# A change to a kernel

A Trainium2 kernel in raw Bass. Each change is traced through the code before it is run; then its result is given, and at the end why.

## The inputs

From the reference program:

~~~python
D_MODEL = 1024
BATCH = 1
SEQ = 256
DEPTH = 2
CHUNK = 64
N_MIXERS = 2
N_A_LAYERS = (DEPTH + 1) // 2
N_B_LAYERS = DEPTH // 2
EPS = 1e-6
RET_HEADS = 4
RET_QK_DIM = D_MODEL // RET_HEADS
RET_V_DIM = 2 * RET_QK_DIM
RET_V_WIDTH = RET_HEADS * RET_V_DIM
RET_IN_WIDTH = 2 * D_MODEL + 2 * RET_V_WIDTH
ROPE_BASE = 10000.0
SGU_BLOCK = 128
SGU_GROUPS = 8
SGU_FFN = 6 * D_MODEL
SGU_HALF = SGU_FFN // 2
SGU_GROUP_DIM = SGU_HALF // SGU_GROUPS
PEER_HEADS = 8
PEER_NKEYS = 128
PEER_EXPERTS = PEER_NKEYS * PEER_NKEYS
PEER_KEY_DIM = 256
PEER_HALF = PEER_KEY_DIM // 2
PEER_TOPK = 16
PEER_TOKEN_BLOCK = 128
DEPTH_2 = 1
MEM_LEN = 256
ATT_WIDTH = D_MODEL // 2
HEAD_DIM = 64
N_ATT_HEADS = ATT_WIDTH // HEAD_DIM
CONV_WIDTH = D_MODEL - ATT_WIDTH
CONV_K = 3
DILATED_PATTERNS = ((128, 1), (512, 4), (2048, 16))
N_MEM_HEADS = 4
MEM_HEAD_DIM = D_MODEL // N_MEM_HEADS
D_FF = 4 * D_MODEL
NORM_EPS = 1e-6
NEG_INF = -1e30
IN_COLS = 3 * ATT_WIDTH + 3 * CONV_WIDTH
def setup_inputs(seed=0):
    out = dict(first_inputs(seed))
    for name, value in second_inputs(seed + 1).items():
        if name != "x":
            out[name + "_2"] = value
    return out
def setup_inputs(seed=0):
    import zlib
    import numpy as np
    out = dict(_drawn_inputs(seed))
    spreads = {}
    factors = {'sgu_b_in': 4.619,
     'sgu_ln_g': 4.043,
     'sgu_ln_b': 7.774,
     'g_mix_2': 3.757,
     'g_attn_out_2': 8.0,
     'g_conv_out_2': 8.0,
     'g_xattn_2': 8.0,
     'g_mem_2': 8.0,
     'g_mlp_2': 4.993,
     'g_final_2': 2.736}
    for name, (base, spread) in spreads.items():
        noise = np.random.default_rng([zlib.crc32(name.encode()), seed]).standard_normal(out[name].shape)
        drawn = base * np.exp(spread * noise) if base else spread * noise
        out[name] = __import__('jax').numpy.asarray(drawn.astype(out[name].dtype))
    for name, factor in factors.items():
        out[name] = (out[name] * factor).astype(out[name].dtype)
    return out
~~~

## The kernel

This version passes the check below. Parts that the changes do not touch are left out, as marked.

~~~python
import collections
from contextlib import ExitStack
import numpy as np
import concourse.bass as bass
from concourse import mybir
F32 = mybir.dt.float32
F32R = mybir.dt.float32r
BF16 = mybir.dt.bfloat16
I32 = mybir.dt.int32
U32 = mybir.dt.uint32
ALU = mybir.AluOpType
ACT = mybir.ActivationFunctionType
AX_X = mybir.AxisListType.X
P = 128
D = 1024
S = 256
TT = S // P
KD = D // P
EPS = 1e-6
CHUNK = 64
RET_HEADS = 4
# ... lines 22 to 32 left out
HEADS = 8
HD = 64
MEM_HEADS = 4
NEG = -1e30
LOWEST = -3.0e38
R = 4
RH = 4
BN = 512
BK = 4
ROW_SLOTS = 8
DOTS = 16
# ... lines 44 to 50 stand in the diff
EXIT_AT = 170
# ... lines 52 to 63 left out
def matrices(w):
    out = [(("ret_in",), w["ret_w_in"][0], 8, range(12)), (("ret_out",), w["ret_w_out"][0], 16, range(2)),
# ... lines 66 to 69 left out
            (("mem_kv",), w["w_kv_mem_2"], 8, range(4)), (("w_in",), w["w_in_2"], 8, (2, 0, 1, 4, 5, 3)),
            (("w_out",), w["w_out_2"], 8, range(2)), (("q_mem",), w["w_q_mem_2"], 8, range(2)),
            (("o_mem",), w["w_o_mem_2"], 8, range(2)), (("up",), w["w_up_2"], 8, range(8)),
# ... lines 73 to 80 stand in the diff
    for l in range(2):
# ... lines 82 to 97 left out
def ada_places():
    place, before, held = [], [], {}
# ... lines 100 to 107 left out
def numbered(names):
    return {name: i for i, name in enumerate(names)}
def sums_in_order():
    out = [("ret_in", c) for c in range(12)] + [("ret_y", h) for h in range(RET_HEADS)] + [("ret_out", c) for c in range(2)]
# ... lines 112 to 119 stand in the diff
    return numbered(out)
def small_in_order():
    def turned(n):
        return [("hT", n, t, g) for t, g in (sorted(ALL, key=lambda p: p[1]) if n in BY_HALVES else ALL)]
# ... lines 124 to 126 left out
    for l in range(2):
        out += turned(1 + 2 * l)
        out += [("scores", l, c, t) for c in range(4) for t in range(TT)]
        if l == 1:
            out += mods(11) + turned(6)
# ... lines 132 to 141 stand in the diff
    return numbered(out)
def two_blocks(nc, w, out):
# ... lines 144 to 162 stand in the diff
    paired = {i for l in range(2) for i in range(query_first[l], query_first[l] + 10)} | set(range(kv_first, kv_first + 10))
# ... lines 164 to 167 left out
    with ExitStack() as ctx:
# ... lines 169 to 175 left out
        ring = sb("ring", [P, R, BK, BN])
# ... lines 177 to 185 left out
        ident = sb("ident", [P, P])
# ... lines 187 to 190 left out
        ms = sb("ms", [P, TT])
        eps = sb("eps", [P, 2])
        root = sb("root", [P, TT])
        rstd = sb("rstd", [P, TT])
        hp = [sb("head_even", [P, 8]), sb("head_odd", [P, 8])]
        hs = hp[0]
        col = sb("col", [P, 65])
        def at(name, offset, *shape, dt=F32):
            assert offset + int(np.prod(shape)) <= ARENA, name
            return nc.alloc_sbuf_tensor_at(name, [P, *shape], dt, offset=arena_base + 4 * offset)[:]
        hT_high, hT_low = at("hT_high", 0, KD, S, dt=F32R), at("hT_low", 2048, KD, S, dt=F32R)
        hT = (hT_high, hT_low)
# ... lines 203 to 239 left out
        b_h = at("b_h", 4096, TT, D)
        b_qT, b_kT, b_v = at("b_qT", 4096, 4, S), at("b_kT", 5120, 4, S), at("b_v", 6144, TT, 512)
# ... lines 242 to 250 stand in the diff
        f_t, f_out = at("f_t", 20480, 2, 4, S), at("f_out", 20480, TT, D)
        part, ss_last = ms, hp[1][:, 0:TT]
        final_gain, mix_gain, x_gain, f_gain, out_gain = gain[:, 0, :], mod[:, 1, 1, :], gain[:, 1, :], gain[:, 0, :], gain[:, 1, :]
        pair = [ctx.enter_context(nc.psum_tensor(f"pair{i}", [P, 2, 512], F32)) for i in range(3)]
        small = [ctx.enter_context(nc.psum_tensor(f"small{i}", [P, 512], F32)) for i in range(2)]
        w_in = [sem(f"w_in{i}") for i in range(R)]
        w_high, w_low = sem("w_high"), sem("w_low")
        t_high = sem("t_high")
        w_used = sem("w_used")
        sum_ready = sem("sum_ready")
        sum_taken = [sem(f"sum_taken{i}") for i in range(3)]
        small_ready = sem("small_ready")
# ... lines 263 to 270 left out
        first_in = [sem(f"first_in{k}") for k in range(KD)]
# ... lines 272 to 287 left out
        mem_in, hyb_in = sem("mem_in"), sem("hyb_in")
        sq_ready, cms_ready, croot_ready, mcv_ready = sem("sq_ready"), sem("cms_ready"), sem("croot_ready"), sem("mcv_ready")
        smax_ready, e_ready, p_ready = sem("smax_ready"), sem("e_ready"), sem("p_ready")
        arow_ready = sem("arow_ready")
        relu_ready, a_ready, a_low = sem("relu_ready"), sem("a_ready"), sem("a_low")
        out_ready, out_done = sem("out_ready"), sem("out_done")
        dve_step, act_step, pool_step = sem("dve_step"), sem("act_step"), sem("pool_step")
# ... lines 295 to 297 left out
            def did(ins, signal=step, value=None):
                if signal is step:
                    count[0] += 1
                    value = count[0]
                ins.then_inc(signal, 1)
                pending[signal.name] = (signal, value)
            def settle():
                for signal, value in pending.values():
                    eng.wait_ge(signal, value)
                pending.clear()
# ... lines 308 to 314 left out
        def block_after(mat, n):
            return min(mat_ends[mat + (n,)][0] + 2, limit - 1)
        def taken_sum(name):
            i = SUM[name]
            return sum_taken[i % 3], i // 3 + 1
        def taken_small(name):
            i = SMALL[name]
            return small_taken[i % 2], i // 2 + 1
        def sum_of(name):
            return pair[SUM[name] % 3]
        def small_of(name):
            return small[SMALL[name] % 2]
# ... lines 327 to 376 left out
        bc = lambda ap, shape: ap.broadcast_to(shape)
        @block.sync
        def _(sp):
            sp.dma_start(col[:], w["cols"]).then_inc(c_in, 16)
# ... lines 381 to 384 left out
            sp.dma_start(ident[:], w["ident"]).then_inc(cst_in, 16)
            for i in range(limit):
                if i >= R:
                    wait_block_free(sp, i - R)
                sp.dma_start(ring[:, i % R], blocks[i]).then_inc(w_in[i % R], 16)
# ... lines 390 to 398 left out
        def _(pool):
            def load_gain(dst, row, signal):
                pool.dma_start(dst, bc(row.rearrange("(a d) -> a d", a=1), [P, D])).then_inc(signal, 16)
            def gathers(l):
                for s in range(TT * PICKS):
                    if s % TOPK == 0:
                        pool.wait_ge(idx_ready, l * UNITS + s // TOPK + 1)
                    if s == OPEN_AT:
                        pool.wait_ge(small_ready, SMALL[("scores", l, 3, TT - 1)] + 1)
                        if l == 0:
                            pool.dma_start(s_wsT, w["ws_turned"]).then_inc(ws_in, 16)
# ... lines 410 to 416 stand in the diff
                        load_gain(final_gain, w["norm_final"], gain_in[0])
                    if SLOT_BEFORE[l][s] is not None:
# ... lines 419 to 423 left out
            def convolution():
# ... lines 425 to 437 left out
                pool.wait_ge(*taken_sum(("w_in", 3)))
# ... lines 439 to 464 left out
            pool.dma_start(s_vbias, bc(w["sgu_b_in"][0:1, HALF:2 * HALF], [P, HALF])).then_inc(sgu_in, 16)
            pool.dma_start(s_bs.rearrange("p g i -> p (g i)"), bc(w["sgu_b_s"].rearrange("a g i -> a (g i)"), [P, GROUPS * P])).then_inc(sgu_in, 16)
            modulation_rows(range(8, 9))
            pool.dma_start(s_lng, bc(w["sgu_ln_g"], [P, HALF])).then_inc(ln_in, 16)
            pool.dma_start(s_lnb, bc(w["sgu_ln_b"], [P, HALF])).then_inc(ln_in, 16)
# ... lines 470 to 472 left out
            pool.dma_start(m_row_gain, bc(w["g_mem_2"].rearrange("(a d) -> a d", a=1), [P, D])).then_inc(mem_gain_in, 16)
# ... lines 474 to 482 left out
        def _(pe):
            def open_sum(name):
                i = SUM[name]
                if i >= 3:
                    pe.wait_ge(sum_taken[i % 3], i // 3)
            def open_small(name):
                i = SMALL[name]
                if i >= 2:
                    pe.wait_ge(small_taken[i % 2], i // 2)
            def split(i):
                pe.wait_ge(w_low, i + 1)
                return ring_high[:, high_at[i]], ring_low[:, i % R]
# ... lines 495 to 501 stand in the diff
                    for j, (a, b) in enumerate(((a_high, high), (a_high, low), (a_low, high))):
                        mm = nc.tensor.matmul(acc[:, t, :], a, b[:, k, :], start=(first and k == 0 and j == 0),
                                              stop=(last and k == BK - 1 and j == 2))
                return mm
            def rows_product(name, mat, n, lhs, kt, before=None, apart=0):
                open_sum(name)
                order = k_order(mat, kt)
                end = len(order) - 1
                def tile(step, t):
                    return tile_product(sum_of(name), mat, n, step, order[step], lhs, t, step == 0, step == end)
                for step in range(len(order) - apart):
                    if before:
                        before(order[step])
                    for t in range(TT):
                        mm = tile(step, t)
                    mm.then_inc(sum_ready if step == end else w_used, 1)
                for t in range(TT if apart else 0):
                    for step in range(len(order) - apart, len(order)):
                        if before and t == 0:
                            before(order[step])
                        mm = tile(step, t)
                        if t == TT - 1:
                            mm.then_inc(sum_ready if step == end else w_used, 1)
                    if t == 0:
                        mm.then_inc(half_ready, 1)
# ... lines 527 to 564 left out
            def turn_group(n, h, t, g):
                pe.wait_ge(h_ready, h_count(n, t, g))
                name = ("hT", n, t, g)
                open_small(name)
                for k in range(4):
                    mm = nc.tensor.transpose(small_of(name)[:, k * P:(k + 1) * P],
                                             h[:, t, (4 * g + k) * P:(4 * g + k + 1) * P], ident[:])
                mm.then_inc(small_ready, 1)
            def turn_rows(n, h, tiles=range(TT)):
                if TT - 1 in tiles:
                    keep_running(("hT", n, tiles[0], 0), FILL.get(n, 0))
# ... lines 576 to 692 left out
                            first_tile(5, ("w_in", 2), ("w_in",), 2, step)
# ... lines 694 to 740 left out
            def sgu():
# ... lines 742 to 752 left out
                def mix(b):
# ... lines 754 to 761 left out
                    mm.then_inc(small_ready, 1)
                def mix_next(kb):
# ... lines 764 to 766 left out
                    pe.wait_ge(us_done, 2 * kb + 2)
# ... lines 768 to 771 left out
            def softmax_turned(tag, h, blocks_of):
                name = (tag + "T", h)
                open_small(name)
                for q, src in enumerate(blocks_of):
                    mm = nc.tensor.transpose(small_of(name)[:, q * P:(q + 1) * P], src, ident[:])
                mm.then_inc(small_ready, 1)
# ... lines 778 to 848 stand in the diff
                    open_sum(name)
                    acc = sum_of(name)
                    for t in range(TT):
                        for e in range(2):
                            mm = nc.tensor.matmul(acc[:, t, 0:S], n_qT[:, 2 * h + e, t * P:(t + 1) * P],
# ... lines 854 to 860 stand in the diff
                    name = ("matto", h)
                    open_small(name)
                    for e in range(2):
                        for m in range(2):
                            mm = nc.tensor.matmul(small_of(name)[:, e * S:(e + 1) * S],
                                                  m_v[:, m, h * S + e * P:h * S + (e + 1) * P], n_pT[:, h % 2, m, :],
                                                  start=(m == 0), stop=(m == 1))
                    mm.then_inc(small_ready, 1)
                def later_heads(kb):
# ... lines 870 to 875 left out
                    for h in (2, 3):
                        pe.wait_ge(*taken_small(("matto", h)))
                columns_product(("q_mem", 0), ("q_mem",), 0, hT, before=parts_of_hT(7), during=turn_late(7, b_h))
                pe.wait_ge(*taken_sum(("q_mem", 0)))
# ... lines 880 to 884 left out
                pe.wait_ge(*taken_sum(("q_mem", 1)))
# ... lines 886 to 889 left out
                for h in range(2):
                    pe.wait_ge(*taken_small(("matto", h)))
                rows_product(("o_mem", 0), ("o_mem",), 0, n_oT, KD, later_heads)
                def first_half(kb):
                    if kb == 1:
                        for t in range(TT):
                            turn_group(8, b_h, t, 0)
# ... lines 897 to 915 left out
        def _(dve):
# ... lines 917 to 920 left out
            def lows(upto):
                while split_blocks[0] <= upto:
                    i = split_blocks[0]
                    dve.wait_ge(w_high, i + 1)
                    did(V.tensor_tensor(ring_low[:, i % R], ring[:, i % R], ring_high[:, high_at[i]].bitcast(F32), ALU.subtract),
                        w_low, i + 1)
                    split_blocks[0] += 1
            lowered = [0]
            def low_of(dst, high, full, name=None, signal=(dve_step, None)):
                lowered[0] += 1
                dve.wait_ge(t_high, lowered[0])
                did(V.tensor_tensor(dst, full, high.bitcast(F32), ALU.subtract), *(taken_small(name) if name else signal))
# ... lines 933 to 1313 left out
            def sgu():
# ... lines 1315 to 1351 left out
                for b in range(CU // 2):
                    name = ("mixed", b)
                    dve.wait_ge(small_ready, SMALL[name] + 1)
# ... lines 1355 to 1361 left out
                    if b % 2 == 0:
                        dve.wait_ge(*taken_sum(("sgu_u", b // 2)))
# ... lines 1364 to 1376 left out
                lows_and_adas(first_block_of[("sgu_out", 1)] + 3, (2, 2, 2))
                first_half_scaled(p_h, mod[:, 1, 1, :])
# ... lines 1379 to 1426 stand in the diff
                did(V.tensor_tensor(b_uT[:, :, 2:258], sum_of(name)[:, :, :].rearrange("p a (b t) -> p (a b) t", t=S), b_cgT, ALU.mult),
# ... lines 1428 to 1462 stand in the diff
                    did(V.scalar_tensor_tensor(out=b_att[:, t, :], in0=b_att[:, t, :], scalar=rstd[:, t:t + 1], in1=b_ga,
                                               op0=ALU.mult, op1=ALU.mult), arow_ready, t + 1)
                for t in range(TT):
# ... lines 1466 to 1474 stand in the diff
            def memory():
                lows(block_after(("q_mem",), 0))
# ... lines 1477 to 1483 left out
                def head_max(h):
                    name, hm = ("matt", h), hp[h % 2]
# ... lines 1486 to 1492 stand in the diff
                    dve.sem_inc(taken_sum(name)[0], 1)
                    did(V.reciprocal(hm[:, 6:8], hm[:, 4:6]))
# ... lines 1495 to 1501 stand in the diff
                        head_max(0)
# ... lines 1503 to 1572 left out
        def _(act):
# ... lines 1574 to 1576 left out
            def highs(upto):
                while split_blocks[0] <= upto:
                    i = split_blocks[0]
                    if high_before[i] is not None:
                        wait_block_free(act, high_before[i])
                    act.wait_ge(w_in[i % R], 16 * (i // R + 1))
                    did(A.activation(ring_high[:, high_at[i]], ring[:, i % R], ACT.Copy), w_high, i + 1)
                    split_blocks[0] += 1
            raised = [0]
            def high_of(dst, full):
                raised[0] += 1
                did(A.activation(dst, full, ACT.Copy), t_high, raised[0])
# ... lines 1589 to 1634 left out
            def take_small(name, dst, src):
                act.wait_ge(small_ready, SMALL[name] + 1)
                did(A.activation(dst, src, ACT.Copy), *taken_small(name))
            def take_sum(name, dst, func=ACT.Copy):
                act.wait_ge(sum_ready, SUM[name] + 1)
                did(A.activation(dst, sum_of(name)[:, :, :], func), *taken_sum(name))
            def columns(t):
                return t.rearrange("p (a b) t -> p a (b t)", b=2)
# ... lines 1643 to 1698 left out
                def exponentials(i):
                    act.wait_ge(best_ready, l * UNITS + i + 1)
                    did(A.activation(p_e, p_d, ACT.Exp), exp_ready, l * UNITS + i + 1)
# ... lines 1702 to 1768 left out
            def sgu():
# ... lines 1770 to 1775 left out
                for c in range(6):
# ... lines 1777 to 1780 left out
                    act.wait_ge(sum_ready, SUM[name] + 1)
                    if c == 3:
                        act.wait_ge(v_gained, TT)
                    for q in range(4):
                        f = 4 * c + q
                        did(A.activation(s_u[:, f, :], sum_of(name)[:, q // 2, q % 2 * S:(q % 2 + 1) * S], ACT.Gelu_apprx_tanh,
                                         bias=col[:, 8 + f:9 + f]), *((act_step, None) if q < 3 else taken_sum(name)))
# ... lines 1788 to 1799 left out
                highs(block_after(("sgu_out",), 1))
                load_keys(1)
                last_half_root(3, 0)
# ... lines 1803 to 1846 stand in the diff
                        did(A.activation(n_p[:, h % 2, t, :], sum_of(("matt", h))[:, t, 0:S], ACT.Exp, bias=hp[h % 2][:, 2 + t:3 + t],
                                         scale=rstd[:, t:t + 1], accum_out=hp[h % 2][:, 4 + t:5 + t]), e_ready, 2 * (HEADS + h) + t + 1)
                def turned_and_out(h):
                    for g in (h, h + 1):
                        take_small(("mattT", g), n_pT[:, g % 2, :, :].rearrange("p m t -> p (m t)"), small_of(("mattT", g))[:, :])
                    for g in (h, h + 1):
                        act.wait_ge(small_ready, SMALL[("matto", g)] + 1)
# ... lines 1854 to 1867 left out
            def mlp():
                take_hT(8, ((0, 1), (1, 1)))
                for c in range(8):
                    name = ("up", c)
                    highs(block_after(("up",), c))
                    if c == 0:
# ... lines 1874 to 1876 left out
                        act.sem_inc(root_ready, TT)
# ... lines 1878 to 1890 left out
            act.dma_start(r_pos, bc(w["positions"], [P, S])).then_inc(rope_in, 16)
# ... lines 1892 to 1905 left out
def shape_constants():
# ... lines 1907 to 1909 left out
    decay = np.zeros((RET_HEADS, P, 384), f)
    for h in range(RET_HEADS):
        log_gamma = np.log(1.0 - 2.0 ** (-5.0 - h))
        table = np.exp(log_gamma * np.abs(i - j)) * (j // CHUNK <= i // CHUNK) * RET_QK ** -0.5
        decay[h] = np.concatenate([table[0:P], table[P:S, P:S]], axis=1)
    q, k = np.arange(S)[:, None], np.arange(S)[None, :]
# ... lines 1916 to 1926 stand in the diff
          "peer_u", "peer_v", "norm_final", "mem_2", "g_mix_2", "w_in_2", "conv_w_2", "g_attn_out_2",
# ... lines 1928 to 1935 left out
def kernel(**inputs):
# ... lines 1937 to 1943 left out
    keys = arrays.pop("peer_sub_keys").transpose(0, 4, 1, 2, 3)
# ... lines 1945 to 1956 left out
~~~

## The check

Each version is built for the chip and then run in the instruction-level simulator with its race detector on. The run must end, and the outputs must be finite and agree with the reference within bounds. A version can fail by a data race, a semaphore race, a deadlock, NaN or inf, wrong values, a read of memory that it has not written, or a refusal by the build. The simulator fills memory that was never written with NaN and refuses most reads of bytes that still belong to an earlier tile.

## Change 1, to the kernel above

~~~diff
--- before.py
+++ after.py
@@ -44,7 +44,7 @@
 DIAGS = 4
 STEPS = 16
 LEAD = 7
-CONV_AT = 4
+ATT_PAIRS = 4
 WS_UNIT = 5
 OPEN_AT = 40
 KV_UNIT = 3
@@ -73,8 +73,7 @@
             (("down",), w["w_down_2"], 32, range(2))]
     return out
 def k_order(mat, kt):
-    order = list(range(kt // BK))
-    return order[::-1] if mat == ("w_out",) else order
+    return list(range(kt // BK))
 def pick_slots():
     opened = 2 * [{0: (0, 1, 2, 3, 4, 6, 7), OPEN_AT: (5,)}]
     at, before, held = [], [], {}
@@ -112,8 +111,7 @@
     out += [("query", 0, c) for c in range(4)] + [("peer", 0, t) for t in range(TT)]
     out += [("sgu_v", c) for c in range(6)] + [("sgu_u", c) for c in range(6)] + [("sgu_out", c) for c in range(2)]
     out += [("query", 1, c) for c in range(4)] + [("peer", 1, t) for t in range(TT)]
-    out += [("w_in", 2), ("w_in", 0), ("w_in", 1), ("att", 0), ("w_in", 4), ("att", 1), ("w_in", 5), ("att", 2), ("w_in", 3)]
-    out += [("att", h) for h in range(3, HEADS)]
+    out += [("w_in", 2), ("w_in", 0), ("w_in", 1), ("att", 0), ("w_in", 4), ("att", 1), ("att", 2), ("w_in", 5), ("att", 3), ("w_in", 3)]
     out += [("w_out", c) for c in range(2)]
     out += [("q_mem", 0), ("matt", 0), ("matt", 1), ("q_mem", 1), ("matt", 2), ("matt", 3)]
     out += [("o_mem", c) for c in range(2)] + [("up", c) for c in range(8)] + [("down", c) for c in range(2)]
@@ -132,10 +130,10 @@
         if l == 0:
             out += turned(2) + mods(8, 9)
             out += [("mixed", b) for b in range(CU // 2)] + mods(10)
-    out += turned(5) + [("attT", 0)]
-    for h in range(HEADS):
-        out += [("atto", h)] + ([("attT", h + 1)] if h + 1 < HEADS else []) + ([("conv_sq",)] if h == CONV_AT else [])
-    out += [("att_rows", t) for t in range(TT)] + turned(7)
+    def heads_turned(b):
+        return [("attT", 2 * b), ("attT", 2 * b + 1)]
+    out += turned(5) + heads_turned(0) + [("atto", 0)] + heads_turned(1) + heads_turned(2) + [("atto", 1), ("atto", 2)] + heads_turned(3)
+    out += [("atto", 3)] + [("att_rows", t) for t in range(TT)] + [("conv_sq",)] + turned(7)
     for h in range(0, MEM_HEADS, 2):
         out += [("mattT", h), ("mattT", h + 1), ("matto", h), ("matto", h + 1)]
     out += turned(8)
@@ -144,19 +142,23 @@
     MATS = matrices(w)
     blocks, first_block_of = [], {}
     for name, ap, kt, ns in MATS:
+        inner = len(ns) if name == ("w_out",) else 1
         for n in ns:
-            first_block_of[name + (n,)] = len(blocks)
-            for kb in k_order(name, kt):
-                blocks.append(ap[n, kb].rearrange("p (k n) -> p k n", k=BK))
+            first_block_of[name + (n,)] = len(blocks) + (n if inner > 1 else ns.index(n) * (kt // BK))
+        places = [(n, kb) for n in ns for kb in k_order(name, kt)]
+        for n, kb in sorted(places, key=lambda place: place[1]) if inner > 1 else places:
+            blocks.append(ap[n, kb].rearrange("p (k n) -> p k n", k=BK))
     SUM = sums_in_order()
     SMALL = small_in_order()
+    def block_of(mat, n, step):
+        return first_block_of[mat + (n,)] + step * (2 if mat == ("w_out",) else 1)
     ends_sum, mat_ends = {}, {}
     for (name, _, kt, ns) in MATS:
         for n in ns:
             label = name + (n - 6 if name == ("sgu_v",) else n,)
-            last = first_block_of[name + (n,)] + kt // BK - 1
+            last = block_of(name, n, kt // BK - 1)
             ends_sum[last] = ("kv", n + 1) if name == ("mem_kv",) else ("sum", SUM[label] + 1)
-            mat_ends[name + (n,)] = [first_block_of[name + (n,)] + kt // BK - 1]
+            mat_ends[name + (n,)] = [last]
     limit = len(blocks)
     kv_first = first_block_of[("mem_kv", 0)]
     query_first = [first_block_of[("query", l, 0)] for l in range(2)]
@@ -242,9 +244,9 @@
         b_bgT, b_cgT, b_uT = at("b_bgT", 7168, 4, S), at("b_cgT", 8192, 4, S), at("b_uT", 9216, 4, 258)
         b_cv, b_sq = at("b_cv", 10248, 4, S), at("b_sq", 11272, 4, S)
         b_mT = (at("b_m_high", 12296, KD, S, dt=F32R), at("b_m_low", 14344, KD, S, dt=F32R))
-        b_sm, b_p, b_pT = at("b_sm", 16392, 2, 384), at("b_p", 17160, 2, 384), at("b_pT", 17928, 2, 384)
-        b_att, b_mask, b_many = at("b_att", 18696, TT, 512), at("b_mask", 21256, 384), at("b_many", 21640, 384)
-        b_rs, b_ga, b_cvn = at("b_rs", 20488, S), at("b_ga", 20744, 512), b_sq
+        b_e, b_pT = at("b_e", 16392, 2, 2, 384), (at("b_pT_even", 17928, 2, 384), at("b_pT_odd", 21640, 2, 384))
+        b_att, b_mask, b_stat = at("b_att", 18696, TT, 512), at("b_mask", 21256, 384), at("b_stat", 22408, 2, 4, 4)
+        b_rs, b_ga, b_cvn, b_rows = at("b_rs", 20488, S), at("b_ga", 20744, 512), b_sq, at("b_rows", 23040, TT, 512)
         n_qT, n_p, n_pT = at("n_qT", 6144, KD, S), at("n_p", 8192, 2, TT, S), at("n_pT", 9216, 2, TT, S)
         n_oT = (at("n_o_high", 10240, KD, S, dt=F32R), at("n_o_low", 12288, KD, S, dt=F32R))
         f_a = (at("f_a_high", 4096, 32, S, dt=F32R), at("f_a_low", 12288, 32, S, dt=F32R))
@@ -410,7 +412,6 @@
                     if l == 1 and s == 2 * OPEN_AT:
                         load_gain(mix_gain, w["g_mix_2"], mix_gain_in)
                         pool.dma_start(b_mask, w["att_mask"]).then_inc(hyb_in, 16)
-                        pool.dma_start(b_many, w["att_many"]).then_inc(hyb_in, 16)
                         pool.dma_start(b_ga, bc(w["g_attn_out_2"].rearrange("(a d) -> a d", a=1), [P, 512])).then_inc(hyb_in, 16)
                     if l == 1 and s == PICKS + TOPK:
                         pool.wait_ge(dot_ready, TT * PICKS + PICKS)
@@ -495,7 +496,7 @@
             def tile_of(lhs, k, t):
                 return lhs[:, t, k, :] if len(lhs.shape) == 4 else lhs[:, k, t * P:(t + 1) * P]
             def tile_product(acc, mat, n, step, kb, lhs, t, first, last):
-                high, low = split(first_block_of[mat + (n,)] + step)
+                high, low = split(block_of(mat, n, step))
                 for k in range(BK):
                     kk = kb * BK + k
                     a_high, a_low = tile_of(lhs[0], kk, t), tile_of(lhs[1], kk, t)
@@ -778,71 +779,92 @@
             def hybrid():
                 turn_rows(5, b_h, (1,))
                 second_tile(5, ("w_in", 2), ("w_in",), 2)
-                def att_scores(h):
-                    name = ("att", h)
+                def att_scores(b):
+                    name = ("att", b)
                     open_sum(name)
-                    acc = sum_of(name)
-                    lo = h % 2 * HD
-                    for t in range(TT):
-                        mm = nc.tensor.matmul(acc[:, t, 0:(t + 1) * P], b_qT[lo:lo + HD, h // 2, t * P:(t + 1) * P],
-                                              b_kT[lo:lo + HD, h // 2, 0:(t + 1) * P], start=True, stop=True)
+                    for j in range(2):
+                        lo = j * HD
+                        half = sum_of(name)[:, j, :]
+                        for t in range(TT):
+                            keys = (t + 1) * P
+                            to = half[:, t * S:t * S + keys]
+                            nc.tensor.matmul(to, ident[:], b_mask[:, t * P:t * P + keys], start=True, stop=False, skip_group_check=True)
+                            mm = nc.tensor.matmul(to, b_qT[lo:lo + HD, b, t * P:(t + 1) * P], b_kT[lo:lo + HD, b, 0:keys],
+                                                  start=False, stop=True, skip_group_check=True)
                     mm.then_inc(sum_ready, 1)
-                def att_turn(h):
-                    pe.wait_ge(p_ready, h + 1)
-                    softmax_turned("att", h, [b_p[:, h % 2, q * P:(q + 1) * P] for q in range(3)])
-                def att_out(h):
-                    pe.wait_ge(*taken_small(("attT", h)))
-                    name = ("atto", h)
+                def att_turn(b):
+                    pe.wait_ge(e_ready, 4 * (b + 1))
+                    for j in range(2):
+                        softmax_turned("att", 2 * b + j, [b_e[:, b % 2, j, q * P:(q + 1) * P] for q in range(3)])
+                def att_out(b):
+                    for j in range(2):
+                        pe.wait_ge(*taken_small(("attT", 2 * b + j)))
+                    name = ("atto", b)
                     open_small(name)
-                    o, pT = small_of(name), b_pT[:, h % 2, :]
-                    vh = b_v[:, :, h * HD:(h + 1) * HD]
-                    nc.tensor.matmul(o[:, 0:HD], pT[:, 0:P], vh[:, 0, :], start=True, stop=True)
-                    nc.tensor.matmul(o[:, HD:2 * HD], pT[:, P:2 * P], vh[:, 0, :], start=True, stop=False)
-                    nc.tensor.matmul(o[:, HD:2 * HD], pT[:, 2 * P:3 * P], vh[:, 1, :], start=False, stop=True)\
-                        .then_inc(small_ready, 1)
+                    for j in range(2):
+                        h, pT = 2 * b + j, b_pT[b % 2][:, j, :]
+                        o = [small_of(name)[:, (2 * t + j) * HD:(2 * t + j + 1) * HD] for t in range(TT)]
+                        vh = b_v[:, :, h * HD:(h + 1) * HD]
+                        nc.tensor.matmul(o[0], pT[:, 0:P], vh[:, 0, :], start=True, stop=True)
+                        nc.tensor.matmul(o[1], pT[:, P:2 * P], vh[:, 0, :], start=True, stop=False)
+                        mm = nc.tensor.matmul(o[1], pT[:, 2 * P:3 * P], vh[:, 1, :], start=False, stop=True)
+                    mm.then_inc(small_ready, 1)
+                def chunk(c, kb):
+                    columns_product(("w_in", c), ("w_in",), c, hT, parts=(kb,))
                 columns_product(("w_in", 0), ("w_in",), 0, hT)
                 columns_product(("w_in", 1), ("w_in",), 1, hT)
+                pe.wait_ge(hyb_in, 16 * 2)
                 for c in range(2):
                     pe.wait_ge(*taken_sum(("w_in", c)))
                 att_scores(0)
-                columns_product(("w_in", 4), ("w_in",), 4, hT)
+                chunk(4, 0)
                 att_scores(1)
+                chunk(4, 1)
                 att_turn(0)
-                columns_product(("w_in", 5), ("w_in",), 5, hT)
+                att_scores(2)
+                chunk(5, 0)
                 pe.wait_ge(*taken_sum(("w_in", 2)))
-                for h in range(HEADS):
-                    att_out(h)
-                    if h + 2 < HEADS:
-                        att_scores(h + 2)
-                    if h + 1 < HEADS:
-                        att_turn(h + 1)
-                    if h == 0:
-                        columns_product(("w_in", 3), ("w_in",), 3, hT)
-                    if h == CONV_AT:
+                att_out(0)
+                att_turn(1)
+                chunk(5, 1)
+                att_scores(3)
+                att_turn(2)
+                chunk(3, 0)
+                att_out(1)
+                att_out(2)
+                att_turn(3)
+                chunk(3, 1)
+                att_out(3)
+                for t in range(TT):
+                    pe.wait_ge(arow_ready, t + 1)
+                    name = ("att_rows", t)
+                    open_small(name)
+                    for q in range(4):
+                        mm = nc.tensor.transpose(small_of(name)[:, q * P:(q + 1) * P], b_att[:, t, q * P:(q + 1) * P], ident[:])
+                    mm.then_inc(small_ready, 1)
+                for t in range(TT):
+                    pe.wait_ge(*taken_small(("att_rows", t)))
+                def out_tile(c, kb, t):
+                    return tile_product(sum_of(("w_out", c)), ("w_out",), c, kb, kb, b_mT, t, kb == 0, kb == 1)
+                for c in range(2):
+                    open_sum(("w_out", c))
+                    for t in range(TT):
+                        mm = out_tile(c, 0, t)
+                    mm.then_inc(w_used, 1)
+                    if c == 0:
                         pe.wait_ge(sq_ready, 1)
                         open_small(("conv_sq",))
                         for q in range(4):
                             mm = nc.tensor.matmul(small_of(("conv_sq",))[:, 0:S], ones[:], b_sq[:, q, :], start=(q == 0), stop=(q == 3))
                         mm.then_inc(small_ready, 1)
-                def halves(kb):
-                    if kb == 1:
-                        pe.wait_ge(mcv_ready, 2)
-                        return
+                pe.wait_ge(mcv_ready, 2)
+                for c in range(2):
                     for t in range(TT):
-                        pe.wait_ge(arow_ready, t + 1)
-                        name = ("att_rows", t)
-                        open_small(name)
-                        for q in range(4):
-                            mm = nc.tensor.transpose(small_of(name)[:, q * P:(q + 1) * P], b_att[:, t, q * P:(q + 1) * P], ident[:])
-                        mm.then_inc(small_ready, 1)
-                    for t in range(TT):
-                        pe.wait_ge(*taken_small(("att_rows", t)))
-                rows_product(("w_out", 0), ("w_out",), 0, b_mT, KD, halves)
-                def first_half(kb):
-                    if kb == 0:
-                        for t in range(TT):
-                            turn_group(7, b_h, t, 0)
-                rows_product(("w_out", 1), ("w_out",), 1, b_mT, KD, first_half)
+                        if c == 1 and t == 1:
+                            for tile in range(TT):
+                                turn_group(7, b_h, tile, 0)
+                        mm = out_tile(c, 1, t)
+                    mm.then_inc(sum_ready, 1)
             def memory():
                 def scores(h):
                     name = ("matt", h)
@@ -854,7 +876,7 @@
                                                   m_kT[:, 2 * h + e, :], start=(e == 0), stop=(e == 1))
                     mm.then_inc(sum_ready, 1)
                 def turn(h):
-                    pe.wait_ge(p_ready, HEADS + h + 1)
+                    pe.wait_ge(p_ready, h + 1)
                     softmax_turned("matt", h, [n_p[:, h % 2, t, m * P:(m + 1) * P] for m in range(2) for t in range(TT)])
                 def attend(h):
                     pe.wait_ge(*taken_small(("mattT", h)))
@@ -1379,48 +1401,43 @@
                 lows(block_after(("sgu_out",), 1))
                 last_product_and_norm(3, ("sgu_out", 1), tmp, mod[:, 0, 2, :], p_h, mod[:, 1, 1, :], mod[:, 1, 0, :], MOD[1, 3])
             def hybrid():
-                def att_max(h):
-                    name = ("att", h)
+                def att_max(b):
+                    name, stat = ("att", b), b_stat[:, b % 2]
                     dve.wait_ge(sum_ready, SUM[name] + 1)
-                    for t, (a, b) in enumerate(((0, P), (P, 384))):
-                        did(V.tensor_tensor(b_sm[:, h % 2, a:b], sum_of(name)[:, t, 0:b - a], b_mask[:, a:b], ALU.add),
-                            *((dve_step, None) if t == 0 else taken_sum(name)))
-                    settle()
-                    for t, (a, b) in enumerate(((0, P), (P, 384))):
-                        did(V.tensor_reduce(hp[h % 2][:, t:t + 1], b_sm[:, h % 2, a:b], AX_X, ALU.max))
-                    settle()
-                    did(V.tensor_scalar(hp[h % 2][:, 2:4], hp[h % 2][:, 0:2], -(HD ** -0.5), None, ALU.mult), smax_ready, h + 1)
-                def att_sum(h):
-                    dve.wait_ge(e_ready, 2 * (h + 1))
-                    for t, (a, b) in enumerate(((0, P), (P, 384))):
-                        e = b_sm[:, h % 2, a:b]
-                        did(V.tensor_tensor_reduce(out=b_p[:, h % 2, a:b], in0=e, in1=b_many[:, a:b], scale=1.0, scalar=0.0,
-                                                   op0=ALU.mult, op1=ALU.add, accum_out=hp[h % 2][:, 4 + t:5 + t]),
-                            *((dve_step, None) if t == 0 else (p_ready, h + 1)))
-                    settle()
-                    did(V.reciprocal(hp[h % 2][:, 6:8], hp[h % 2][:, 4:6]))
-                    settle()
-                def att_step(h):
-                    if h + 1 < HEADS:
-                        att_sum(h + 1)
-                    name = ("atto", h)
+                    for t in range(TT):
+                        did(V.tensor_reduce(stat[:, 0, 2 * t:2 * t + 2], sum_of(name)[:, :, t * S:t * S + (t + 1) * P],
+                                            AX_X, ALU.max))
+                    settle()
+                    did(V.tensor_scalar(stat[:, 1, :], stat[:, 0, :], -(HD ** -0.5), None, ALU.mult), smax_ready, b + 1)
+                def att_sum(b):
+                    stat = b_stat[:, b % 2]
+                    dve.wait_ge(e_ready, 4 * (b + 1))
+                    dve.sem_inc(taken_sum(("att", b))[0], 1)
+                    did(V.reciprocal(stat[:, 3, :], stat[:, 2, :]))
+                    settle()
+                def att_take(b):
+                    name, split_heads = ("atto", b), dict(t=TT, j=2)
                     dve.wait_ge(small_ready, SMALL[name] + 1)
-                    did(V.tensor_tensor(b_att[:, :, h * HD:(h + 1) * HD],
-                                        small_of(name)[:, 0:TT * HD].rearrange("p (t e) -> p t e", e=HD),
-                                        bc(hp[h % 2][:, 6:8].unsqueeze(2), [P, TT, HD]), ALU.mult), *taken_small(name))
-                    settle()
-                    if h + 2 < HEADS:
-                        att_max(h + 2)
+                    did(V.tensor_tensor(b_att[:, :, b * P:(b + 1) * P].rearrange("p t (j e) -> p t j e", j=2),
+                                        small_of(name)[:, 0:2 * P].rearrange("p (t j e) -> p t j e", **split_heads),
+                                        bc(b_stat[:, b % 2, 3, :].rearrange("p (t j) -> p t j", **split_heads).unsqueeze(3), [P, TT, 2, HD]), ALU.mult),
+                        *taken_small(name))
+                    settle()
+                out_first = first_block_of[("w_out", 0)]
                 for c in (2, 0, 1):
                     lows(block_after(("w_in",), c))
                 did(V.memset(b_uT[:, :, 0:2], 0.0))
-                dve.wait_ge(hyb_in, 16 * 3)
+                dve.wait_ge(hyb_in, 16 * 2)
                 att_max(0)
+                lows(block_after(("w_in",), 4) - 1)
+                att_max(1)
+                lows(block_after(("w_in",), 4))
                 att_sum(0)
-                lows(block_after(("w_in",), 4))
-                att_max(1)
+                att_max(2)
+                lows(block_after(("w_in",), 5) - 1)
+                att_sum(1)
+                att_take(0)
                 lows(block_after(("w_in",), 5))
-                att_step(0)
                 name = ("w_in", 5)
                 dve.wait_ge(sum_ready, SUM[name] + 1)
                 dve.wait_ge(*taken_sum(("w_in", 4)))
@@ -1428,35 +1445,22 @@
                     *taken_sum(name))
                 settle()
                 dve.sem_inc(conv_in_ready, 1)
-                lows(block_after(("w_in",), 3))
-                for h in range(1, CONV_AT + 1):
-                    att_step(h)
-                name = ("conv_sq",)
-                dve.wait_ge(small_ready, SMALL[name] + 1)
-                did(V.tensor_scalar(b_rs, small_of(name)[:, 0:S], 1.0 / 512, EPS, ALU.mult, ALU.add), *taken_small(name))
+                att_sum(2)
+                att_max(3)
+                lows(out_first)
+                att_take(1)
+                att_take(2)
+                att_sum(3)
+                lows(out_first + 1)
+                att_take(3)
+                for t in range(TT):
+                    did(V.tensor_tensor_reduce(out=b_rows[:, t, :], in0=b_att[:, t, :], in1=b_att[:, t, :],
+                                               scale=1.0, scalar=0.0, op0=ALU.mult, op1=ALU.add, accum_out=hs[:, t:t + 1]))
+                settle()
+                did(V.tensor_scalar(ms[:], hs[:, 0:2], 1.0 / 512, EPS, ALU.mult, ALU.add))
                 settle()
                 dve.sem_inc(cms_ready, 1)
                 dve.wait_ge(croot_ready, 1)
-                did(V.reciprocal(b_rs, b_rs))
-                settle()
-                for q in range(4):
-                    did(V.scalar_tensor_tensor(out=b_cvn[:, q, :], in0=b_cv[:, q, :], scalar=col[:, 32 + q:33 + q], in1=b_rs,
-                                               op0=ALU.mult, op1=ALU.mult))
-                settle()
-                dve.sem_inc(mcv_ready, 1)
-                low_of(b_mT[1][:, 4:8, :], b_mT[0][:, 4:8, :], b_cvn)
-                settle()
-                dve.sem_inc(mcv_ready, 1)
-                for h in range(CONV_AT + 1, HEADS):
-                    att_step(h)
-                for t in range(TT):
-                    did(V.tensor_tensor_reduce(out=b_sq.rearrange("p a b -> p (a b)")[:, t * 512:(t + 1) * 512], in0=b_att[:, t, :], in1=b_att[:, t, :],
-                                               scale=1.0, scalar=0.0, op0=ALU.mult, op1=ALU.add, accum_out=hs[:, t:t + 1]))
-                settle()
-                did(V.tensor_scalar(ms[:], hs[:, 0:2], 1.0 / 512, EPS, ALU.mult, ALU.add))
-                settle()
-                dve.sem_inc(cms_ready, 1)
-                dve.wait_ge(croot_ready, 2)
                 did(V.reciprocal(rstd[:], root[:]))
                 settle()
                 for t in range(TT):
@@ -1466,9 +1470,25 @@
                     name = ("att_rows", t)
                     low_of(b_mT[1][:, 0:4, t * P:(t + 1) * P], b_mT[0][:, 0:4, t * P:(t + 1) * P],
                            small_of(name)[:, :].rearrange("p (k t) -> p k t", t=P), name)
-                lows(block_after(("w_out",), 0))
+                lows(out_first + 2)
+                name = ("conv_sq",)
+                dve.wait_ge(small_ready, SMALL[name] + 1)
+                did(V.tensor_scalar(b_rs, small_of(name)[:, 0:S], 1.0 / 512, EPS, ALU.mult, ALU.add), *taken_small(name))
+                settle()
+                dve.sem_inc(cms_ready, 1)
+                dve.wait_ge(croot_ready, 2)
+                did(V.reciprocal(b_rs, b_rs))
+                settle()
+                for q in range(4):
+                    did(V.scalar_tensor_tensor(out=b_cvn[:, q, :], in0=b_cv[:, q, :], scalar=col[:, 32 + q:33 + q], in1=b_rs,
+                                               op0=ALU.mult, op1=ALU.mult))
+                settle()
+                dve.sem_inc(mcv_ready, 1)
+                low_of(b_mT[1][:, 4:8, :], b_mT[0][:, 4:8, :], b_cvn)
+                settle()
+                dve.sem_inc(mcv_ready, 1)
+                lows(out_first + 5)
                 product_by_halves(7, ("w_out", 0), 0, x_gain)
-                lows(block_after(("w_out",), 1))
                 lows_hT(7, ((0, 0), (1, 0)))
                 product_by_halves(7, ("w_out", 1), 1, x_gain)
                 lows_hT(7, ((0, 1), (1, 1)))
@@ -1486,7 +1506,7 @@
                     dve.wait_ge(sum_ready, SUM[name] + 1)
                     did(V.tensor_reduce(hm[:, 0:2], sum_of(name)[:, :, 0:S], AX_X, ALU.max))
                     settle()
-                    did(V.tensor_tensor(hm[:, 2:4], hm[:, 0:2], ms[:], ALU.mult), smax_ready, HEADS + h + 1)
+                    did(V.tensor_tensor(hm[:, 2:4], hm[:, 0:2], ms[:], ALU.mult), smax_ready, ATT_PAIRS + h + 1)
                 def head_probs(h):
                     name, hm = ("matt", h), hp[h % 2]
                     dve.wait_ge(e_ready, 2 * (HEADS + h + 1))
@@ -1495,7 +1515,7 @@
                     settle()
                     for t in range(TT):
                         did(V.tensor_scalar(n_p[:, h % 2, t, :], n_p[:, h % 2, t, :], hm[:, 6 + t:7 + t], None, ALU.mult),
-                            *((dve_step, None) if t == 0 else (p_ready, HEADS + h + 1)))
+                            *((dve_step, None) if t == 0 else (p_ready, h + 1)))
                     settle()
                 for h in range(0, MEM_HEADS, 2):
                     if h == 0:
@@ -1803,44 +1823,55 @@
                 take_hT(3, ((0, 0), (0, 1)))
                 last_half_root(3, 1)
             def hybrid():
-                def exponentials(h):
-                    act.wait_ge(smax_ready, h + 1)
-                    for t, (a, b) in enumerate(((0, P), (P, 384))):
-                        sm = b_sm[:, h % 2, a:b]
-                        did(A.activation(sm, sm, ACT.Exp, bias=hp[h % 2][:, 2 + t:3 + t], scale=HD ** -0.5), e_ready, 2 * h + t + 1)
-                def take_turned(h):
-                    take_small(("attT", h), b_pT[:, h % 2, :], small_of(("attT", h))[:, 0:384])
-                chunks = ((2, b_v), (0, columns(b_qT)), (1, columns(b_kT)), (4, columns(b_cgT)), (5, None), (3, columns(b_bgT)))
-                for step, (c, dst) in enumerate(chunks):
+                def exponentials(b):
+                    act.wait_ge(smax_ready, b + 1)
+                    stat = b_stat[:, b % 2]
+                    for t in range(TT):
+                        for j in range(2):
+                            i = 2 * t + j
+                            did(A.activation(b_e[:, b % 2, j, t * P:t * P + (t + 1) * P], sum_of(("att", b))[:, j, t * S:t * S + (t + 1) * P], ACT.Exp,
+                                             bias=stat[:, 1, i:i + 1], scale=HD ** -0.5, accum_out=stat[:, 2, i:i + 1]), e_ready, 4 * b + i + 1)
+                def take_turned(b):
+                    for j in range(2):
+                        name = ("attT", 2 * b + j)
+                        take_small(name, b_pT[b % 2][:, j, :], small_of(name)[:, 0:384])
+                out_first = first_block_of[("w_out", 0)]
+                for c, dst in ((2, b_v), (0, columns(b_qT)), (1, columns(b_kT))):
                     highs(block_after(("w_in",), c))
-                    if dst is not None:
-                        take_sum(("w_in", c), dst)
-                    if step >= 3:
-                        take_turned(step - 3)
-                    if step >= 2:
-                        exponentials(step - 2)
-                for h in range(2, HEADS - 1):
-                    take_turned(h + 1)
-                    if h + 2 < HEADS:
-                        exponentials(h + 2)
-                    if h == CONV_AT:
-                        act.wait_ge(cms_ready, 1)
-                        did(A.activation(b_rs, b_rs, ACT.Sqrt), croot_ready, 1)
-                        act.wait_ge(mcv_ready, 1)
-                        high_of(b_mT[0][:, 4:8, :], b_cvn)
-                act.wait_ge(cms_ready, 2)
-                did(A.activation(root[:], ms[:], ACT.Sqrt), croot_ready, 2)
+                    take_sum(("w_in", c), dst)
+                exponentials(0)
+                highs(block_after(("w_in",), 4) - 1)
+                exponentials(1)
+                highs(block_after(("w_in",), 4))
+                take_sum(("w_in", 4), columns(b_cgT))
+                take_turned(0)
+                exponentials(2)
+                highs(block_after(("w_in",), 5) - 1)
+                take_turned(1)
+                highs(block_after(("w_in",), 5))
+                take_turned(2)
+                exponentials(3)
+                highs(out_first + 1)
+                take_turned(3)
+                take_sum(("w_in", 3), columns(b_bgT))
+                act.wait_ge(cms_ready, 1)
+                did(A.activation(root[:], ms[:], ACT.Sqrt), croot_ready, 1)
                 for t in range(TT):
                     act.wait_ge(small_ready, SMALL[("att_rows", t)] + 1)
                     high_of(b_mT[0][:, 0:4, t * P:(t + 1) * P], small_of(("att_rows", t))[:, :].rearrange("p (k t) -> p k t", t=P))
-                highs(block_after(("w_out",), 1))
+                highs(out_first + 2)
+                act.wait_ge(cms_ready, 2)
+                did(A.activation(b_rs, b_rs, ACT.Sqrt), croot_ready, 2)
+                act.wait_ge(mcv_ready, 1)
+                high_of(b_mT[0][:, 4:8, :], b_cvn)
+                highs(out_first + 5)
                 take_hT(7, ((0, 0), (1, 0)))
             def memory():
                 take_hT(7, ((0, 1), (1, 1)))
                 def queries(c):
                     take_sum(("q_mem", c), columns(n_qT[:, 4 * c:4 * c + 4, :]))
                 def exponentials(h):
-                    act.wait_ge(smax_ready, HEADS + h + 1)
+                    act.wait_ge(smax_ready, ATT_PAIRS + h + 1)
                     if h >= 2:
                         act.wait_ge(*taken_small(("mattT", h - 2)))
                     for t in range(TT):
@@ -1916,11 +1947,11 @@
     many = np.zeros((S, S), f)
     for window, dilation in ((128, 1), (512, 4), (2048, 16)):
         many += (k <= q) & (q - k <= window) & ((q - k) % dilation == 0)
-    mask = np.where(many > 0, 0.0, NEG).astype(f)
+    mask = np.where(many > 0, np.log(np.maximum(many, 1)) * HD ** 0.5, NEG).astype(f)
     fold = lambda m: np.ascontiguousarray(np.concatenate([m[0:P, 0:P], m[P:S]], axis=1))
     half = RET_QK // 2
     inv_freq = (1.0 / (f(ROPE_BASE) ** (np.arange(half, dtype=f) / f(half)))).astype(f)
-    return {"ident": np.eye(P, dtype=f), "decay": decay, "att_mask": fold(mask), "att_many": fold(many),
+    return {"ident": np.eye(P, dtype=f), "decay": decay, "att_mask": fold(mask),
             "inv_freq": inv_freq, "iota": np.tile(np.arange(TOPK, dtype=f), (P, 1))}
 INPUTS = ["x", "c", "positions", "norm_mix", "norm_ffn", "ada_w", "ada_b", "ret_w_in", "ret_w_out", "sgu_w_in",
           "sgu_b_in", "sgu_ln_g", "sgu_ln_b", "sgu_w_s", "sgu_b_s", "sgu_w_out", "peer_w_query", "peer_sub_keys",
~~~

### Trace

1. Hunks in order.
   - Constants: `CONV_AT` goes, `ATT_PAIRS = 4` comes, and `k_order` is always ascending.
   - Sum order: four head pairs `("att", b)`. Small order: pairs of `attT`, four `atto`, then rows, then `conv_sq`.
   - Blocks: `w_out` is interleaved by kb; `block_of` is new.
   - Arena: `b_e`, two `b_pT`, `b_stat`, `b_rows`; `b_many` goes.
   - Pool: one DMA fewer on `hyb_in`.
   - PE: mask added by an identity matmul, `w_in` 4, 5 and 3 in chunks, `w_out` by tiles.
   - DVE and ACT: new orders; `taken_sum` for `att` moves behind `e_ready`; `smax_ready` and `p_ready` are renumbered. Host: the mask holds log counts.

2. Mask arithmetic. Folded columns are 0:128 for t=0 and 128:384 for t=1, matching `b_mask[:, t * P:t * P + keys]`. The value log(many)·8 times scale 1/8 gives log(many), so exp yields many·exp(s). Masked entries give 0, and the diagonal is always allowed. The values agree.

3. Does a second `start=True` damage a neighbour in the bank? Head j uses bank j, columns 0:128 then 256:512. The t=1 start clears the bank's bits, but the t=0 group is complete and the Trainium skill's PSUM page says bits, not data, are cleared. `atto` likewise finishes each group before the next start. The K=64 matmuls at rows 0 and 64 write different banks. Closed.

4. Arena. `b_e` 16392..17928, even pT ..18696, `b_att` ..19720, `b_rs` 20488..20744, `b_ga` ..21256, mask ..21640, odd pT ..22408, `b_stat` ..22440, `b_rows` 23040..24064. None overlap. ARENA and the other tenants near 23040 are left out.

5. DMA count. The removed load leaves two, and both PE and DVE wait `16 * 2`. PE now reads `b_mask` and waits before `att_scores(0)`. Closed.

6. Buffer reuse. `exponentials(2)` rewrites `b_e[0]` after `take_turned(0)`; `take_turned(2)` rewrites the even pT after a `small_ready` that follows `att_out(0)`, and matmuls complete in program order. `b_stat` slot 0, row 3: `att_take(0)` precedes `att_sum(2)`. Slot 1: `att_take(1)` precedes `att_sum(3)`. Closed by DVE program order with `settle()`.

7. Sum numbers. Before `w_in` 2 there are 18+6+14+6 = 44. So w_in2=44, w_in0=45, w_in1=46, att0=47, w_in4=48, att1=49, att2=50, w_in5=51, att3=52, w_in3=53, w_out 54 and 55. Pairs by i%3: att2 opens on att0's pair after `att_sum(0)`, att3 on att1's after `att_sum(1)`, and w_in3 on att2's after `att_sum(2)`. All of these are reachable.

8. Does `sum_ready` rise in that order? PE runs `att_scores(0)` (48), `chunk(4, 0)`, `att_scores(1)`, `chunk(4, 1)`. By the shown split a non-final block signals `w_used`, so att1 raises the count to 49 and w_in4 to 50. The numbering expects w_in4 at 49 and att1 at 50: swapped. Later ones match: att2 51, w_in5 52, att3 53, w_in3 54.

9. Who is hurt on the PSUM side? `att_max(1)` waits 50, when both are done. `take_sum(("w_in", 4), ...)` waits only 49, but ACT has already passed `exponentials(1)`, whose `smax_ready` 2 follows DVE's wait for 50. This read is protected. No deadlock: `chunk(4, 1)` needs its last block L lowered, and `lows(block_after(("w_in",), 1))` already reaches L.

10. The block side uses the same number: `ends_sum[last] = ("sum", SUM[label] + 1)` frees block L at 49. SP waits `wait_block_free(sp, i - R)` and then loads L+4 into `ring[:, L % 4]`. At 49 the chain is att1, then `chunk(4, 0)`, which waited `w_low` for block L-1 only. DVE reads `ring[:, L % 4]` in `lows` for block L, signalled one higher on `w_low`. `chunk(4, 1)` is what waits for that, and it comes after 49. ACT's read of the slot is covered through `taken_sum(("w_in", 1))`, after `highs` to L. DVE's is not: before att1 PE waits for `hyb_in`, ACT's taken sums and `w_low` for L-1, none of which follows DVE's read of L.

11. Do high and low slots also break? ACT's `highs` for L+4 comes after `exponentials(1)`, and DVE's `lows` for L+4 after `att_max(1)`, both beyond 50. So the exposed access is SP's DMA write against DVE's read of the fp32 ring slot. In time DVE probably finishes, since `lows` of L directly follows L-1 while PE does a whole chunk; order by time is not order by semaphore. The body of `wait_block_free` is left out; `ends_sum` is the shown source of its value.

12. `w_out`: blocks F (c0,kb0), F+1 (c1,kb0), F+2, F+3. `block_of` gives F+n+2·step, and PE signals in that order. `highs` and `lows` to F+5 need only F and F+1 free, through `w_used`. w_out0 ends at F+2 and w_out1 at F+3, matching 55 and 56.

13. Small slots: with attT0=s, the order is atto0 s+2, attT2..5 s+3..s+6, atto1 and atto2 s+7 and s+8, attT6 and attT7 s+9 and s+10, atto3 s+11, rows s+12 and s+13, conv_sq s+14. PE opens in that order. attT3 needs atto0 taken, which DVE does after `lows` to L+3; ACT makes those highs before `take_turned(1)`. No cycle. `cms_ready` and `croot_ready` now go rows first, conv second, on both engines; `high_of` and `low_of` keep equal order; `b_cvn` is written after `conv_sq` was read.

14. `e_ready` reaches 16 and memory continues at 17; `smax_ready` continues at 5; `p_ready` restarts at 1 with no earlier user. Consistent.

15. Weighing: values, slots and cycles close. The open item is the swapped `sum_ready` numbers, which release ring block L before its lowering is ordered. A detector working by semaphore order would be expected to report SP's write against DVE's read; a hidden extra wait could spare it. The forecast is a data race, with moderate confidence.

Verdict before the run: it fails with a data race (chance of passing: 45 in 100).

### Result

The version failed with a data race.

~~~text
RaceCondition: Single-core race (core 0)
WRITE(ring) without proper synchronization with prior op READ(ring_low_49) which is PE instruction #4809, but this WRITE is only synchronized with PE instructions through #4806. The current op is SDMA packets on HWDGE queue of SP (qSPDynamicHW) engines 0,1,2,3,4,5,6,7,8,9,10,11,12,13,14,15 (#194 on engine 0).
Prior Instruction I-8539 :  PE Matmult out=[dt.float32@pair0_set:[[1024, 128], [1, 256]]] in=[dt.float32r@hT_high_50_set+1024:[[2048, 128], [1, 256]], dt.float32r@ring_low_49_set+6144:[[8192, 128], [1, 128]]] start_tensor_calc=False stop_tensor_calc=False tile_size=(128, 128) tile_position=(0, 0) 
Current Instruction I-536 :  SP DMACopy wait:S[sum_ready]>=49 out=[dt.float32@ring_set+6144:[[8192, 128], [1, 2048]]] in=[dt.float32@in_w_in_2_set+1835008:[[2048, 128], [1, 2048]]] queue=qSPDynamicHW mode=Copy oob_is_err=True cce_op=AluOpType.bypass single_packet=False ant_dge_precooked=True  update:S[w_in3]+=16
~~~

## Trying a fix

Step 10 found the release: block L is freed at `sum_ready` 49. The message names PE's later `ring_low_49` read (#4809, synchronized through #4806), not the DVE read. Numbers must follow PE's completions; swapping `("w_in", 4)` and `("att", 1)` in the list keeps the chunk interleaving.

~~~diff
--- before.py
+++ after.py
@@ -112,5 +112,5 @@
     out += [("sgu_v", c) for c in range(6)] + [("sgu_u", c) for c in range(6)] + [("sgu_out", c) for c in range(2)]
     out += [("query", 1, c) for c in range(4)] + [("peer", 1, t) for t in range(TT)]
-    out += [("w_in", 2), ("w_in", 0), ("w_in", 1), ("att", 0), ("w_in", 4), ("att", 1), ("att", 2), ("w_in", 5), ("att", 3), ("w_in", 3)]
+    out += [("w_in", 2), ("w_in", 0), ("w_in", 1), ("att", 0), ("att", 1), ("w_in", 4), ("att", 2), ("w_in", 5), ("att", 3), ("w_in", 3)]
     out += [("w_out", c) for c in range(2)]
     out += [("q_mem", 0), ("matt", 0), ("matt", 1), ("q_mem", 1), ("matt", 2), ("matt", 3)]
~~~

`("att", 1)` becomes 48 and `("w_in", 4)` 49, so block L is released at 50, after `chunk(4, 1)`. Pairs change: `w_in` 5 now opens after `att_sum(1)`, and `att` 3 after `w_in` 4 is taken. `att_sum(1)` needs `lows` only to L+3, whose slot `chunk(4, 0)` frees, so no cycle appears. Left-out arena tenants and the unseen body of `columns_product` could still hide a second fault. Chance of passing: 77 in 100.

The patched version passed the check.

The patched version passed the check, which confirms that the changed numbers close the race and bring no deadlock there; it was not run on a chip. The patch cures the fault. With it, `chunk(5, 0)` now waits for `att_sum(1)` before it may reuse its pair. Running `att_scores(1)` after `chunk(4, 1)` would also match the old list, but no run tried it, and it loses the interleaving of `att_scores(1)` with the chunks of `w_in` 4.

## Why change 1 failed

The rule comes from the code. PE raises the shared counter `sum_ready` when a product finishes, so `sums_in_order()` has to list finishing order, and `ends_sum` frees a ring block by that number. Before the change PE ran `w_in` 4 whole and only then `att_scores(1)`, as the list said.

A chip could be harmed too: no semaphore keeps the DMA from replacing weights before the matmuls read them. Whether it lands in time to do so is not run.

The trace in hindsight. The forecast was right: steps 8 and 10 decided it.

Step 11 is false in "the exposed access is SP's DMA write against DVE's read". The reported victim is a PE matmul of `chunk(4, 1)` reading `ring_low`, whose bytes the message treats as `ring`'s; the declaration of `ring_low` is left out. Step 15 repeats it in "SP's write against DVE's read". DVE's read was unordered as well, but the message does not name it.

The result settles step 11's doubt about `wait_block_free`: the DMA does wait for 49.

To carry over. When products sharing one completion counter are split and interleaved, compare the numbering list with the order of final increments, then follow each number into every wait derived from it, including those that let a DMA refill a ring slot.
